# A change to a kernel

A Trainium2 kernel in Tile for eight cores. Each change is traced through the code before it is run; then its result is given, and at the end why.

## The inputs

From the reference program:

~~~python
D_MODEL = 1024
BATCH = 1
SEQ = 1024
DEPTH = 1
N_HEADS = 16
HEAD_DIM = 64
MIX_WIDTH = N_HEADS * HEAD_DIM
N_MIXERS = 2
SB_Q_BLOCK = 128
MOBA_BLOCK = 256
MOBA_TOPK = 3
MOBA_Q_CHUNK = 32
REL_BUCKETS = 32
REL_MAX_DIST = 128
LN_EPS = 1e-5
DEEPNORM_ALPHA = (2.0 * DEPTH) ** 0.25
DEEPNORM_BETA = (8.0 * DEPTH) ** -0.25
NEG_INF = -1e30
kernel_name = "hybrid_stickbreak_moba_deepnorm"
_drawn_inputs = setup_float32
def setup_float32(seed: int = 0) -> dict:
    key = jax.random.key(0)
    kx, kin, kout, kg, kb, kr = jax.random.split(key, 6)
    x = jax.random.normal(kx, (BATCH, SEQ, D_MODEL), jnp.float32)
    w_in = jax.random.normal(kin, (DEPTH, D_MODEL, 4 * MIX_WIDTH), jnp.float32) * D_MODEL ** -0.5
    w_out = (jax.random.normal(kout, (DEPTH, MIX_WIDTH, D_MODEL), jnp.float32)
             * MIX_WIDTH ** -0.5 * DEEPNORM_BETA)
    ln_g = 1.0 + 0.02 * jax.random.normal(kg, (DEPTH, D_MODEL), jnp.float32)
    ln_b = 0.02 * jax.random.normal(kb, (DEPTH, D_MODEL), jnp.float32)
    rel_table = 0.2 * jax.random.normal(kr, (REL_BUCKETS, N_HEADS), jnp.float32)
    return {"x": x, "w_in": w_in, "w_out": w_out, "ln_g": ln_g, "ln_b": ln_b,
            "rel_table": rel_table}
def setup_float32(seed=0):
    import zlib
    import numpy as np
    out = dict(_drawn_inputs(seed))
    spreads = {}
    factors = {}
    for name, (base, spread) in spreads.items():
        noise = np.random.default_rng([zlib.crc32(name.encode()), seed]).standard_normal(out[name].shape)
        drawn = base * np.exp(spread * noise) if base else spread * noise
        out[name] = __import__('jax').numpy.asarray(drawn.astype(out[name].dtype))
    for name, factor in factors.items():
        out[name] = (out[name] * factor).astype(out[name].dtype)
    return out
def setup_inputs():
    return {k: jnp.asarray(v).astype(jnp.bfloat16) for k, v in setup_float32(0).items()}
~~~

## The kernel

This version passes the check below.

~~~python
from contextlib import ExitStack
import concourse.bass as bass
import concourse.tile as tile
from concourse import mybir
from concourse.kernels.custom_comms.operand import DstId, remote_transfer
from concourse.libnrt import PhysicalAddress, logical_to_physical_core_id
from concourse.replica_groups import get_dma_mask_from_physical
F32 = mybir.dt.float32
BF = mybir.dt.bfloat16
AF = mybir.ActivationFunctionType
ALU = mybir.AluOpType
ET = mybir.EngineType
ALPHA = 2.0 ** 0.25
EPS = 1e-5
CORES = [list(range(8))]
GROUPS = [(256, 512), (0, 256), (768, 1024), (512, 768)]
def input_shard_spec():
    return {}
def kernel(tc, ins, outs):
    nc = tc.nc
    x, w_in, w_out = ins["x"], ins["w_in"], ins["w_out"]
    out = outs[0]
    PS = bass.MemoryType.PSUM
    NG = len(GROUPS)
    with ExitStack() as es:
        cp = es.enter_context(tc.tile_pool(name="const", bufs=1))
        wp = es.enter_context(tc.tile_pool(name="work", bufs=1))
        ep = es.enter_context(tc.tile_pool(name="wexp", bufs=7))
        pp = es.enter_context(tc.tile_pool(name="psum", bufs=1, space=PS))
        uid = [0]
        def bank(i, shape, dt, name):
            uid[0] += 1
            return pp.tile(shape, dt, name=f"{name}{uid[0]}", offset=2048 * i)
        es.enter_context(tc.manual_schedule(engines={ET.PE, ET.Activation, ET.Pool, ET.SP, ET.DVE}))
        ident = cp.tile([128, 128], BF, name="ident")
        negone = cp.tile([128, 128], BF, name="negone")
        negtri = cp.tile([128, 128], BF, name="negtri")
        ones1 = cp.tile([128, 128], BF, name="ones1")
        nhalf = cp.tile([128, 1], F32, name="nhalf")
        warm = cp.tile([128, 512], BF, name="warm")
        nc.vector.memset(warm[:], 0.0)
        nc.vector.memset(ones1[:], 1.0)
        nc.vector.memset(negone[:], -1.0)
        nc.vector.memset(nhalf[:], -0.5)
        nc.gpsimd.affine_select(out=ident[:], in_=ones1[:], pattern=[[1, 128]], base=0,
                                channel_multiplier=-1, compare_op=ALU.is_equal, fill=0.0)
        nc.gpsimd.affine_select(out=negtri[:], in_=negone[:], pattern=[[-1, 128]], base=0,
                                channel_multiplier=1, compare_op=ALU.is_ge, fill=0.0)
        big = cp.tile([128, 4, 128], BF, name="big")
        keep = cp.tile([128, 4, 128], BF, name="keep")
        nc.vector.memset(big[:], 1e30)
        nc.gpsimd.affine_select(out=keep[:], in_=big[:], pattern=[[0, 4], [1, 128]], base=0,
                                channel_multiplier=-1, compare_op=ALU.is_gt, fill=0.0)
        wps = bank(0, [128, 512], F32, "wps")
        for _ in range(5):
            nc.tensor.matmul(wps[:], lhsT=warm[:, :128], rhs=warm[:], start=True, stop=True)
        xs = wp.tile([128, 2, 1024], BF, name="xs")
        xo = wp.tile([96, 1024], BF, name="xo")
        w = wp.tile([128, 4, 8, 128], BF, name="w")
        wo = wp.tile([128, 8, 1024], BF, name="wo")
        wv = w_in[0].rearrange("(c p) (t e) -> t p c e", p=128, t=4)
        dma = nc.sync.dma_start
        for r in range(2):
            dma(out=xs[:, r, :], in_=x[0][128 * r:128 * r + 128])
        pid = nc.sync.partition_id()
        apid = nc.scalar.partition_id()
        for i, (eng, p) in enumerate(((nc.scalar, apid), (nc.scalar, apid), (nc.sync, pid))):
            eng.dma_start(out=xo[32 * i:32 * i + 32, :], in_=x[0][bass.ds(p * 32 + 256 * (i + 1), 32), :])
        def load_w(t):
            dma(out=w[:, t], in_=wv[t][:, :, bass.ds(pid * 128, 128)])
        load_w(0)
        load_w(1)
        split = []
        for a, b in GROUPS:
            rows = (b - a) // 8
            split.append((rows, 128 // rows))
        avg, tot = {}, {}
        for rows, nq in sorted(set(split)):
            m = cp.tile([128, 128], F32, name=f"avg{nq}")
            for q in range(nq):
                sl = m[:, rows * q:rows * (q + 1)]
                nc.vector.tensor_scalar(sl, ident[:, 0:rows], 1.0 / nq, None, ALU.mult)
                for k in range(1, nq):
                    nc.vector.scalar_tensor_tensor(sl, ident[:, rows * k:rows * (k + 1)], 1.0 / nq, sl,
                                                   ALU.mult, ALU.add)
            avg[nq] = m
            tot[nq] = cp.tile([128, 128], F32, name=f"tot{nq}")
            nc.vector.tensor_scalar(tot[nq][:], m[:], nq / 1024.0, None, ALU.mult)
        mine, ev, ob, og = [], [], [], []
        for (a, b), (rows, nq) in zip(GROUPS, split):
            mine.append(wp.tile([128, 8, rows], BF, name=f"mine{a}"))
            ev.append(wp.tile([128, 8, rows], BF, name=f"ev{a}"))
            ob.append(wp.tile([128, 1024 // nq], BF, name=f"ob{a}"))
            og.append(wp.tile([rows, 8, 1024], BF, name=f"og{a}"))
        out_sems = [[2 * g + 1] for g in range(NG)]
        for g in range(NG):
            out_sems[g].append(2 * NG + 3 + g)
        mx = wp.tile([128, 96, 8], BF, name="mx")
        xg = [wp.tile([128, 256, 8], BF, name=f"xg{i}") for i in range(3)]
        cc = es.enter_context(tc.collective(replica_groups=CORES, sems=3 * NG + 5,
                                            shared_outs=[t[:] for t in ev + og + xg]))
        xT = [wp.tile([128, 4, 256], BF, name=f"xT{i}") for i in range(2)]
        qT = wp.tile([128, 1024], BF, name="qT")
        kT = wp.tile([128, 1024], BF, name="kT")
        gT = wp.tile([128, 1024], F32, name="gT")
        V = wp.tile([128, 8, 128], BF, name="V")
        nacc, nz = [0], [0]
        acc_at = [4]
        deferred = []
        def flush(n=1):
            for _ in range(min(n, len(deferred))):
                deferred.pop(0)()
        def acc_tile(shape, name):
            nacc[0] += 1
            return bank(acc_at[0] + nacc[0] % 2, shape, F32, name)
        def transpose_rb(r):
            cols = slice(128 * r, 128 * r + 128)
            for hf in range(2):
                pT = bank(4 + 2 * r + hf, [128, 4, 128], BF, "pT")
                for i in range(4):
                    dc = 4 * hf + i
                    nc.tensor.transpose(pT[:, i, :], xs[:, r, 128 * dc:128 * dc + 128], ident[:])
                (nc.vector.tensor_copy if hf == 0 else nc.scalar.copy)(xT[hf][:, :, cols], pT[:])
        def transpose_own():
            for hf in range(2):
                pT = bank(2 + hf, [128, 4, 96], BF, "pO")
                for i in range(4):
                    dc = 4 * hf + i
                    nc.tensor.transpose(pT[:, i, :], xo[:, 128 * dc:128 * dc + 128], ident[0:96, 0:96])
                (nc.vector.tensor_copy if hf == 0 else nc.scalar.copy)(
                    mx[:, :, 4 * hf:4 * hf + 4], pT[:].rearrange("p d r -> p r d"))
            incs = []
            for i in range(3):
                incs.append(cc.remote_dma_broadcast_einops(
                    xg[i][:].rearrange("p (r j) d -> p r (j d)", r=8),
                    mx[:, 32 * i:32 * i + 32, :].rearrange("p j d -> p (j d)"),
                    remote_sem=cc.sems[2 * NG + i], repeat="R p f -> S p R f"))
            for i in range(3):
                cc.wait_inc(cc.sems[2 * NG + i], incs[i], acquire=[xg[i][:]])
        def xcols(p, dc):
            return xT[dc // 4][:, dc % 4, :] if p == 0 else xg[p - 1][:, :, dc]
        def xblock(r, dc):
            p, o = r // 2, r % 2
            return xT[dc // 4][:, dc % 4, 128 * o:128 * o + 128] if p == 0 else xg[p - 1][:, 128 * o:128 * o + 128, dc]
        def proj_T(t, dst, scale, p):
            acc = acc_tile([128, 256], "acc")
            for dc in range(8):
                nc.tensor.matmul(acc[:], lhsT=w[:, t, dc, :], rhs=xcols(p, dc), start=dc == 0, stop=dc == 7)
            nc.vector.tensor_scalar(dst[:, 256 * p:256 * p + 256], acc[:], scale, None, ALU.mult)
            flush()
        def proj_V(p):
            acc = acc_tile([128, 2, 128], "accv")
            for i in range(2):
                for dc in range(8):
                    nc.tensor.matmul(acc[:, i, :], lhsT=xblock(2 * p + i, dc), rhs=w[:, 2, dc, :],
                                     start=dc == 0, stop=dc == 7)
            nc.vector.tensor_scalar(V[:, 2 * p:2 * p + 2, :], acc[:], 0.5, None, ALU.mult)
            flush()
        def proj_G(p):
            proj_T(3, gT, 1.0, p)
        def proj_QK(p):
            proj_T(0, qT, 0.125, p)
            proj_T(1, kT, 1.0, p)
        def span(c, kb):
            lo = max(128 * kb, 512 * c)
            return lo, 512 * (c + 1) - lo
        sp, fold = {}, {}
        def softplus_steps(c, slots, at=None):
            work = []
            for kbs in slots:
                zt = bank((0, 2, 6)[nz[0] % 3] if at is None else at, [128, 2, 512], F32, "zs")
                nz[0] += 1
                off = 0
                for kb in kbs:
                    lo, n = span(c, kb)
                    for h in range(2):
                        nc.tensor.matmul(zt[:, h, off:off + n], lhsT=kT[64 * h:64 * h + 64, 128 * kb:128 * kb + 128],
                                         rhs=qT[64 * h:64 * h + 64, lo:lo + n], start=off == 0, stop=True,
                                         skip_group_check=True)
                    off += n
                work.append((kbs, zt, off))
            for kbs, zt, cols in work:
                s = wp.tile([128, 2, cols], BF, name=f"sp{c}_{kbs[0]}")
                nc.scalar.activation(s[:], zt[:, :, :cols], AF.Softplus)
                folds, off = [], 0
                for kb in kbs:
                    n = span(c, kb)[1]
                    if kb >= 4 * c:
                        nc.gpsimd.affine_select(out=s[:, :, off:off + 128], in_=s[:, :, off:off + 128],
                                                pattern=[[0, 2], [1, 128]], base=0, channel_multiplier=-1,
                                                compare_op=ALU.is_gt, fill=0.0)
                    sp[c, kb] = (s, off)
                    if kb > 0:
                        folds.append((c, kb, s, off, n))
                    off += n
                if folds:
                    deferred.append(lambda folds=folds: [fold_step(*f) for f in folds])
        def fold_step(c, kb, s, off, n):
            t = wp.tile([128, n], BF, name=f"fold{c}_{kb}")
            cols = slice(off, off + n)
            nc.vector.tensor_tensor(t[0:64, :], s[0:64, 0, cols], s[64:128, 0, cols], ALU.add)
            nc.vector.tensor_tensor(t[64:128, :], s[64:128, 1, cols], s[0:64, 1, cols], ALU.add)
            if kb < 4 * c + 3:
                prev = fold[c, kb]
                pn = prev.shape[1]
                nc.vector.tensor_tensor(t[:, n - pn:], t[:, n - pn:], prev[:], ALU.add)
            fold[c, kb - 1] = t
        transpose_rb(0)
        transpose_rb(1)
        transpose_own()
        proj_QK(0)
        nc.vector.tensor_copy(w[0:1, 2, 0, 0:1], qT[0:1, 0:1])
        load_w(2)
        load_w(3)
        dma(out=wo[:], in_=w_out[0].rearrange("(c p) f -> p c f", p=128))
        xres = []
        for a, b in GROUPS:
            rows = (b - a) // 8
            nq = 128 // rows
            xr = wp.tile([128, 1024 // nq], BF, name=f"xr{a}")
            for q in range(nq):
                dma(out=xr[rows * q:rows * (q + 1), :],
                    in_=x[0][bass.ds(pid * rows + a, rows), 1024 // nq * q:1024 // nq * (q + 1)])
            xres.append(xr)
        lngb = {}
        for rows, nq in sorted(set(split)):
            f = 1024 // nq
            lg = cp.tile([128, f], BF, name=f"lg{nq}")
            lb = cp.tile([128, f], BF, name=f"lb{nq}")
            for t, src in ((lg, ins["ln_g"]), (lb, ins["ln_b"])):
                for q in range(nq):
                    dma(out=t[rows * q:rows * (q + 1), :], in_=src[0:1, f * q:f * (q + 1)].broadcast_to([rows, f]))
            lngb[nq] = (lg, lb)
        proj_QK(1)
        proj_T(0, qT, 0.125, 2)
        softplus_steps(0, [(3, 2), (1,), (0,)])
        proj_T(1, kT, 1.0, 2)
        proj_QK(3)
        proj_V(3)
        softplus_steps(1, [(7, 6), (5,), (4,)])
        proj_V(2)
        proj_V(1)
        proj_G(3)
        softplus_steps(1, [(3,), (2,), (1,)])
        proj_G(2)
        proj_G(1)
        softplus_steps(1, [(0,)], at=0)
        gate = wp.tile([128, 1024], F32, name="gate")
        th = wp.tile([128, 1024], F32, name="th")
        def make_tanh(a, b):
            nc.scalar.activation(th[:, a:b], gT[:, a:b], AF.Tanh, scale=0.5)
        def slots(g):
            return [(g, kb) for kb in range(GROUPS[g][1] // 128 - 2, -1, -2)]
        def geometry(g, k0):
            a, b = GROUPS[g]
            res, off = [], 0
            for kb in (k0, k0 + 1):
                lo = max(128 * kb, a)
                res.append((kb, lo, b - lo, off))
                off += b - lo
            return res, off
        ne = [0]
        def logits(batch, hook=None):
            zs = []
            for g, k0 in batch:
                a, b = GROUPS[g]
                c = a // 512
                zt = bank((2, 6, 4)[ne[0] % 3], [128, 2, 512], F32, "ze")
                ne[0] += 1
                zs.append(zt)
                geo, cols = geometry(g, k0)
                for kb, lo, n, off in geo:
                    for h in range(2):
                        hp = slice(64 * h, 64 * h + 64)
                        nc.tensor.matmul(zt[:, h, off:off + n], lhsT=kT[hp, 128 * kb:128 * kb + 128],
                                         rhs=qT[hp, lo:lo + n], start=off == 0, stop=False, skip_group_check=True)
                for kb, lo, n, off in geo:
                    clo = max(lo, 128 * (kb + 1))
                    if clo < b:
                        ft = fold[c, kb]
                        co = clo - (512 * (c + 1) - ft.shape[1])
                        for h in range(2):
                            hp = slice(64 * h, 64 * h + 64)
                            nc.tensor.matmul(zt[:, h, off + clo - lo:off + n], lhsT=negone[hp, :],
                                             rhs=ft[hp, co:co + b - clo], start=False, stop=False,
                                             skip_group_check=True)
            res = []
            for (g, k0), zt in zip(batch, zs):
                a, b = GROUPS[g]
                c = a // 512
                geo, cols = geometry(g, k0)
                for kb, lo, n, off in geo:
                    st, so = sp[c, kb]
                    so += lo - span(c, kb)[0]
                    for h in range(2):
                        nc.tensor.matmul(zt[:, h, off:off + n], lhsT=negtri[:], rhs=st[:, h, so:so + n],
                                         start=False, stop=off > 0, skip_group_check=True)
                if hook is not None:
                    hook()
                wt = ep.tile([128, 2, 512], BF, name="wt", tag="wt")
                nc.scalar.activation(wt[:, :, :cols], zt[:, :, :cols], AF.Exp)
                res.append((g, k0, wt))
            return res
        oaccs = {}
        def masks(items):
            for g, k0, wt in items:
                if k0 * 128 >= GROUPS[g][0]:
                    for _, _, _, off in geometry(g, k0)[0]:
                        nc.vector.tensor_tensor(wt[:, :, off:off + 128], wt[:, :, off:off + 128], keep[:, 0:2, :],
                                                ALU.min)
        def make_gate(a, b):
            nc.vector.scalar_tensor_tensor(gate[:, a:b], th[:, a:b], 1.0, gT[:, a:b], ALU.add, ALU.mult)
        def av(items):
            for g, k0, wt in items:
                a, b = GROUPS[g]
                if g not in oaccs:
                    oaccs[g] = bank((0, 1, 0, 6)[g], [128, 256], F32, "oacc")
                oacc = oaccs[g]
                geo, _ = geometry(g, k0)
                for kb, lo, n, off in reversed(geo):
                    first = kb == b // 128 - 1
                    pieces = [(0, 128), (128, n - 128)] if kb * 128 >= a and not first else [(0, n)]
                    for po, m in pieces:
                        o = lo - a + po
                        for h in range(2):
                            nc.tensor.matmul(oacc[64 * h:64 * h + 64, o:o + m], lhsT=V[:, kb, 64 * h:64 * h + 64],
                                             rhs=wt[:, h, off + po:off + po + m], start=first, stop=kb == 0,
                                             skip_group_check=True)
                if k0 == 0:
                    send_rows(g, oacc)
        def send_rows(g, oacc):
            a, b = GROUPS[g]
            nc.vector.tensor_tensor(mine[g][:].rearrange("p s f -> p (s f)"), oacc[:, :b - a],
                                    gate[:, a:b], ALU.mult)
            inc = cc.remote_dma_broadcast_einops(ev[g][:], mine[g][:], remote_sem=cc.sems[2 * g],
                                                 rearrange="R p S f -> S p R f", local_sem=cc.sems[3 * NG + 3])
            cc.wait_inc(cc.sems[2 * g], inc, acquire=[ev[g][:]])
        ys, hs, mvs, pms, rss = {}, {}, {}, {}, {}
        def out_proj(g, bk, steps=range(8)):
            rows, nq = split[g]
            f = 1024 // nq
            if g not in ys:
                yb = bank(bk, [128, 512], F32, "y")
                ys[g], pms[g] = yb[:, :f], yb[:, f:f + 2]
            for R in steps:
                for q in range(nq):
                    nc.tensor.matmul(ys[g][rows * q:rows * (q + 1), :], lhsT=ev[g][:, R, :],
                                     rhs=wo[:, R, f * q:f * (q + 1)], start=R == 0, stop=R == 7,
                                     tile_position=(0, rows * q))
        def stats(g, how):
            a, b = GROUPS[g]
            rows, nq = split[g]
            f = 1024 // nq
            mv = cp.tile([128, 2], F32, name=f"mv{a}")
            h = wp.tile([128, f], F32, name=f"h{a}")
            if how == "act":
                nc.vector.scalar_tensor_tensor(h[:], xres[g][:], ALPHA, ys[g], ALU.mult, ALU.add,
                                               accum_out=mv[:, 0:1])
                sq = wp.tile([128, f], F32, name=f"sq{a}")
                nc.scalar.activation(sq[:], h[:], AF.Square, accum_out=mv[:, 1:2])
            else:
                nc.vector.scalar_tensor_tensor(h[:], xres[g][:], ALPHA, ys[g], ALU.mult, ALU.add)
                st = cp.tile([128, 6], F32, name=f"st{a}")
                nc.vector.bn_stats(st[:], h[:])
                nc.vector.bn_aggr(mv[:], st[:])
                nc.vector.scalar_tensor_tensor(mv[:, 1:2], mv[:, 0:1], mv[:, 0:1], mv[:, 1:2], ALU.mult, ALU.add)
            hs[g], mvs[g] = h, (mv, (avg if how == "dve" else tot)[nq])
        def row_moments(g):
            mv, m = mvs[g]
            nc.tensor.matmul(pms[g], lhsT=m[:], rhs=mv[:], start=True, stop=True)
        def scale_steps(g):
            a, b = GROUPS[g]
            lg = lngb[split[g][1]][0]
            h = hs[g]
            mu = cp.tile([128, 2], F32, name=f"mu{a}")
            nc.vector.tensor_copy(mu[:], pms[g])
            yield
            vv = cp.tile([128, 1], F32, name=f"vv{a}")
            nc.vector.scalar_tensor_tensor(vv[:], mu[:, 0:1], mu[:, 0:1], mu[:, 1:2], ALU.mult, ALU.subtract,
                                           reverse1=True)
            yield
            nc.vector.tensor_scalar(vv[:], vv[:], 0.0, EPS, ALU.max, ALU.add)
            rs = cp.tile([128, 1], F32, name=f"rs{a}")
            nc.gpsimd.tensor_tensor(rs[:], vv[:], nhalf[:], ALU.pow)
            rss[g] = rs
            yield
            nc.vector.scalar_tensor_tensor(h[:], h[:], mu[:, 0:1], lg[:], ALU.subtract, ALU.mult)
            yield
        def scale(g):
            for _ in scale_steps(g):
                pass
        def final_scale(g):
            lb = lngb[split[g][1]][1]
            nc.vector.scalar_tensor_tensor(ob[g][:], hs[g][:], rss[g][:], lb[:], ALU.mult, ALU.add)
        def part(mask, q, n):
            bits = [i for i in range(16) if mask >> i & 1]
            return sum(1 << i for i in bits[q::n])
        nparts = {}
        def own_rows(g):
            rows, nq = split[g]
            f = 1024 // nq
            for q in range(nq):
                nc.scalar.copy(og[g][:, 0, f * q:f * (q + 1)], ob[g][rows * q:rows * (q + 1), :])
        def rows_out(g, npart=1):
            (a, b), (rows, nq) = GROUPS[g], split[g]
            f = 1024 // nq
            n = nq // npart
            nparts[g] = npart
            for arm in tc.SwitchCoreId([ET.Pool, ET.SP]):
                me = arm.logical % 8
                phys = [logical_to_physical_core_id(arm.logical - me + r, arm.node_id_4) for r in range(8)]
                cores = [get_dma_mask_from_physical(p, phys[0]) for p in phys]
                dst = PhysicalAddress.from_phys(phys[0], node_id=arm.node_id_4)
                sems = [cc.sems[i] for i in out_sems[g]]
                for k in range(npart if me else 0):
                    cc.remote_dma_fused([
                        remote_transfer(dst_ids=[DstId(rid=dst.rid, pnc=dst.pnc)],
                                        dma_engine_mask=part(cores[me], q - n * k, n),
                                        remote_sem=sems[k].sem, src=ob[g][rows * q:rows * (q + 1), :],
                                        dst=og[g][:, me, f * q:f * (q + 1)])
                        for q in range(n * k, n * (k + 1))], local_sem=cc.sems[3 * NG + 4])
                if g == NG - 1:
                    cc.wait_inc(cc.sems[3 * NG + 3], NG * nc.gpsimd.remote_dma_broadcast_local_sem_inc,
                                acquire_for_writing=[t[:] for t in mine], block_collective=True)
                    if me:
                        cc.wait_inc(cc.sems[3 * NG + 4], sum(nparts.values()) * cores[me].bit_count(),
                                    acquire_for_writing=[t[:] for t in ob], block_collective=True)
                if me == 0:
                    for k in range(npart):
                        cols = slice(f * n * k, f * n * (k + 1))
                        cc.wait_inc(sems[k], sum(m.bit_count() for m in cores[1:]), acquire=[og[g][:, 1:, cols]])
                        ov = out[0, a:b, cols].rearrange("(r p) f -> p r f", p=rows)
                        dma(out=ov, in_=og[g][:, :, cols])
        A, B, C, D = [slots(g) for g in range(4)]
        w0 = logits(A + B)
        acc_at[0] = 0
        proj_G(0)
        proj_V(0)
        flush(8)
        masks(w0)
        make_tanh(0, 512)
        w1 = logits(C[:3])
        make_gate(0, 512)
        av(w0)
        masks(w1)
        make_tanh(512, 1024)
        w2 = logits([C[3], D[0], D[1]])
        make_gate(512, 1024)
        out_proj(0, 1)
        stats(0, "act")
        out_proj(1, 4)
        stats(1, "act")
        masks(w2)
        av(w1)
        av(w2[:1])
        w3 = logits(D[2:])
        row_moments(0)
        row_moments(1)
        sA, sB, sC, sD = [scale_steps(g) for g in range(4)]
        next(sA)
        next(sB)
        next(sA), next(sB)
        next(sA), next(sB)
        av(w2[1:])
        out_proj(2, 5, range(4))
        av(w3)
        out_proj(2, 5, range(4, 8))
        next(sA)
        final_scale(0)
        own_rows(0)
        rows_out(0)
        next(sB)
        final_scale(1)
        own_rows(1)
        rows_out(1)
        stats(2, "act")
        out_proj(3, 7)
        row_moments(2)
        stats(3, "act")
        next(sC)
        row_moments(3)
        next(sC), next(sC)
        next(sC)
        next(sD)
        final_scale(2)
        own_rows(2)
        rows_out(2, 2)
        next(sD), next(sD)
        next(sD)
        final_scale(3)
        own_rows(3)
        rows_out(3, 2)
~~~

## The check

Each version is built for the chip and then run in the instruction-level simulator with its race detector on. The run must end, and the outputs must be finite and agree with the reference within bounds. A version can fail by a data race, a semaphore race, a deadlock, NaN or inf, wrong values, a read of memory that it has not written, or a refusal by the build. The simulator fills memory that was never written with NaN and refuses most reads of bytes that still belong to an earlier tile. Tile gives a tile its slot at its first write; tiles of one tag take their slots in the order in which the code first writes them, while other ready work may be reordered; a deadlock over slots is found when the kernel is built.

## Change 1, to the kernel above

~~~diff
--- before.py
+++ after.py
@@ -448,44 +448,42 @@
         make_gate(512, 1024)
         out_proj(0, 1)
         stats(0, "act")
-        out_proj(1, 4)
-        stats(1, "act")
+        w3 = logits(D[2:])
+        row_moments(0)
+        out_proj(1, 4, range(4))
+        sA, sB, sC, sD = [scale_steps(g) for g in range(4)]
         masks(w2)
+        next(sA), next(sA), next(sA)
+        next(sA)
         av(w1)
         av(w2[:1])
-        w3 = logits(D[2:])
-        row_moments(0)
-        row_moments(1)
-        sA, sB, sC, sD = [scale_steps(g) for g in range(4)]
-        next(sA)
-        next(sB)
-        next(sA), next(sB)
-        next(sA), next(sB)
-        av(w2[1:])
-        out_proj(2, 5, range(4))
-        av(w3)
-        out_proj(2, 5, range(4, 8))
-        next(sA)
         final_scale(0)
         own_rows(0)
         rows_out(0)
+        out_proj(1, 4, range(4, 8))
+        stats(1, "act")
+        av(w2[1:])
+        av(w3)
+        row_moments(1)
+        out_proj(2, 5)
+        next(sB), next(sB), next(sB)
         next(sB)
+        stats(2, "act")
         final_scale(1)
+        out_proj(3, 7, range(6))
+        row_moments(2)
+        out_proj(3, 7, range(6, 8))
+        next(sC), next(sC), next(sC)
+        stats(3, "act")
         own_rows(1)
         rows_out(1)
-        stats(2, "act")
-        out_proj(3, 7)
-        row_moments(2)
-        stats(3, "act")
         next(sC)
         row_moments(3)
-        next(sC), next(sC)
-        next(sC)
-        next(sD)
+        next(sD), next(sD)
         final_scale(2)
         own_rows(2)
         rows_out(2, 2)
-        next(sD), next(sD)
+        next(sD)
         next(sD)
         final_scale(3)
         own_rows(3)
~~~

### Trace

1. Hunk by hunk (there is a single one).
 - `w3 = logits(D[2:])` and `row_moments(0)` move up in front of the group-1 projection. They touch the `ze` banks, tag `wt`, and bank 1.
 - `out_proj(1, 4)` becomes `range(4)` and later `range(4, 8)`, with `av(w1)` and `av(w2[:1])` between (bank 4).
 - All four steps of `sA`, then `final_scale(0)`, `own_rows(0)`, `rows_out(0)`, come before `av(w2[1:])` and `av(w3)`, so before `send_rows(3)`. They touch `ob`, `og` and the collective semaphores.
 - `stats(1)`, `row_moments(1)` and the `sB` steps move later. `out_proj(2, 5)` is whole again.
 - `out_proj(3, 7)` is split into `range(6)` and `range(6, 8)` around `row_moments(2)` (banks 7 and 5).
 - The `sC` and `sD` steps and `rows_out(1)` are reordered.

2. Shapes. Every group has 256 columns, so `rows` is 32, `nq` is 4 and `f` is 256. `slots` gives A = 2, 0; B = 0; C = 6, 4, 2, 0; D = 4, 2, 0. Hence `w0` has 3 tiles, `w1` 3, `w2` 3 (C's last and D's first two) and `w3` 1, ten `wt` tiles in all.

3. Does the earlier `w3` overrun the seven slots of `ep` (`bufs=7`)? `w0` takes 1 to 3, `w1` 4 to 6, and the first of `w2` takes 7. `av(w0)` stands before `w2 = logits(...)` in PE order, so its reads free three slots for tiles 8, 9 and 10. At `w3`, the live tiles are 3 + 3 + 1 = 7, because `av(w1)` has not run yet. The tenth tile takes the slot of `w0[2]`, whose last reader is `av(w0)`. The pool is exactly full, and no write waits on a later instruction.

4. Logits banks. `bank((2, 6, 4)[ne[0] % 3], ...)` with `ne` 6, 7, 8 for `w2` gives banks 2-3, 6-7, 4-5, and `ne` = 9 for `w3` gives 2-3. The earlier owner of 2-3 is `w2[0]`, last read by its `AF.Exp`, which is in front of the Exp of `w3` on ScalarE and depends on nothing after it. `y` of group 0 is in bank 1, so `w3` does not meet it.

5. Is bank 4 free for `out_proj(1, 4, range(4))`? Its last owner is `w2[2]` (4-5), read by an Exp issued before. Then the accumulation stays open across other matmuls. `start=R == 0` is issued in the first part, `stop=R == 7` in the second, and `if g not in ys` keeps the same tile. What writes between: `av(w1)` and `av(w2[:1])` into `oaccs[2]`, bank 0. The PSUM page of the Trainium skill limits a `first_mm` clear to the bank holding the output and the quadrants written, so bank 4's bits survive. Each `q` writes its own quadrant, `rows * q` = 0, 32, 64, 96, so the four groups in the bank are independent.

6. `oaccs[3]` goes to bank 6, first written in `av(w2[1:])`. The last owner is `w2[1]` (6-7), read by Exp. `y` of group 2 in bank 5 and of group 3 in bank 7 follow the same two-bank tiles, all of whose accesses are earlier. `row_moments(2)` writes `pms[2]`, columns 256 and 257 of bank 5, with `start=True`. That clears bank 5, while the open group of `out_proj(3, 7, range(6))` is in bank 7, untouched.

7. Does any `row_moments` clear a `y` still in use? Group 0: `stats(0)` precedes `row_moments(0)`. Group 1: `out_proj(1, 4, range(4, 8))`, `stats(1)`, then `row_moments(1)`. Group 2: `out_proj(2, 5)`, `stats(2)`, then it. Group 3: the second part, `stats(3)`, then it. In each case the matmul reads `mv`, to which the statistics instructions write, and shares the bank's tile with the reader of `ys[g]`, so it is ordered behind them.

8. Generator steps: four yields each. `sA` gets 3 + 1 before `final_scale(0)`. `sB` gets 3 + 1 after `row_moments(1)` and before `final_scale(1)`. `sC` gets 3 after `row_moments(2)` and 1 after `rows_out(1)`, before `final_scale(2)`. `sD` gets 2 + 1 + 1 after `row_moments(3)`, before `final_scale(3)`. No fifth `next` occurs. `rss[g]` is set in the third step, and the in-place write of `h` in the fourth always precedes `final_scale`.

9. Masks: only D's first slot qualifies (`4 * 128 >= 512`) in `w2`, and `masks(w2)` precedes `av(w2[1:])`. The slot of `w3` has `k0` = 0, below 512, so it needs none. `make_gate(512, 1024)` precedes both remaining `send_rows`.

10. Can the in-order queues of one core close a cycle? PE: `out_proj(0)`, `w3`, `row_moments(0)`, `out_proj(1)` first half, `av(w1)`, and so on. `row_moments(0)` needs the Square of `stats(0)`, which stands before the `w3` Exp on ScalarE and needs only `out_proj(0)`. VectorE: `stats(0)`, `masks(w2)`, `sA`, the `send_rows(2)` product, `final_scale(0)`. `sA` needs `row_moments(0)`, already ahead on PE. ScalarE: `own_rows(0)` waits on `final_scale(0)`, hence on `av(w2[:1])`, which uses Exps already past. The later Square of group 1 waits on PE's second half, which needs only `ev[1]`. Later, `own_rows(1)` stands behind the Square of group 3, which needs `out_proj(3)`, `ev[3]` and no `rows_out(1)`. Every edge points backward.

11. Across cores: `rows_out(0)` now comes before `send_rows(3)`. Suppose core 0 stops at `cc.wait_inc(sems[k], ...)` in front of its own group-3 send. The peers' `rows_out(0)` need `ob[0]`, which needs `ev[0]`, and in program order stand behind the sends and waits of groups 1 and 2. Core 0 issued all of those sends earlier. Peers may then stall on `ev[3]`, but their group-0 rows are already out, so core 0 proceeds and sends. `rows_out(1)` likewise may stand behind work needing `ev[3]`, but all group-3 sends are ahead of it on every core. No ring of waits appears. How the builder lowers a broadcast after a `SwitchCoreId` block is not printed.

12. Semaphore counts. `cc.sems[2 * g]` is one per group; `out_sems` gives 1, 3, 5, 7 and 11, 12, 13, 14, distinct from the input ones 8, 9, 10 and the local 15 and 16. The wait of `NG *` increments on 15 and the `sum(nparts.values())` wait on 16 both stay in `g == NG - 1`, after all four `send_rows` and all four `rows_out`. With `npart` of 1, 1, 2, 2 the sum is still 6. Moving one send past a `rows_out` mixes no increments, as they go to different semaphores.

13. Buffers: `mine`, `ev`, `ob`, `og`, `h`, `mu`, `rs` are named per group and used once, so an earlier group-0 output overwrites nothing pending. Column block 0 of `og[0]` is written by `own_rows(0)` and blocks 1 to 7 remotely, disjoint.

14. Weighing: no fault was found. The riskiest new access is the tenth `wt` tile, with seven live at once; it is closed by `av(w0)` standing before `w2 = logits([C[3], D[0], D[1]])`. The next riskiest is the group-3 broadcast after `rows_out(0)`, closed by the peers' group-0 rows depending only on earlier sends. The forecast is that the version passes.

Verdict before the run: it passes the check (chance of passing: 88 in 100).

### Result

The version passed the check.

## Why change 1 passed

A near version read memory that it had not written, or went out of bounds:

~~~text
concourse.bass_interp.WorkerFailure: Worker process crashed during simulation: 1 (exit code 1)
Worker 1 raised RuntimeError: Attempt to read data for sbuf tensor og256_167 (id: 23) accessed memory that's partially uninitialized
~~~

From that version to this one:

~~~diff
--- before.py
+++ after.py
@@ -459,8 +459,8 @@
         av(w2[:1])
         final_scale(0)
+        own_rows(0)
         rows_out(0)
         out_proj(1, 4, range(4, 8))
         stats(1, "act")
-        own_rows(0)
         av(w2[1:])
         av(w3)
@@ -471,5 +471,4 @@
         stats(2, "act")
         final_scale(1)
-        rows_out(1)
         out_proj(3, 7, range(6))
         row_moments(2)
@@ -478,4 +477,5 @@
         stats(3, "act")
         own_rows(1)
+        rows_out(1)
         next(sC)
         row_moments(3)
~~~

The change places the copy of core 0's own rows and the output DMA anew. On the arm with `me == 0`, `dma(out=ov, in_=og[g][:, :, cols])` reads all eight blocks of `og[g]`. The wait in front of it names `acquire=[og[g][:, 1:, cols]]`, so the semaphore covers blocks 1 to 7 only. Block 0 has one writer, `own_rows(g)`, and Tile derives the dependency from the order in which accesses are traced. The passing version keeps `own_rows(0)` directly before `rows_out(0)` and `own_rows(1)` directly before `rows_out(1)`, so the DMA depends on the ScalarE copies.

The near version traces `rows_out(0)` with `own_rows(0)` only after `stats(1, "act")`. The DMA then has no earlier writer of block 0, and the later copy is merely a write after a read. Its message names `og256_167`, the buffer of group 0 (`a` = 256), as "partially uninitialized": blocks 1 to 7 had a declared arrival, block 0 had none. Group 1 is reversed there in the same way, but the run stopped at `og256`, so the message says nothing of that half. The rule comes from the code together with the message. How worker 1 maps to core 0 is not printed.

On a chip. No chip run of this version is shown, and a pass in the simulator leaves that open.

The trace in hindsight. The forecast was right, but the deciding order was not checked. Step 13 says "Column block 0 of og[0] is written by own_rows(0) and blocks 1 to 7 remotely, disjoint". That is true, yet it never asks whether the copy precedes the DMA that reads all eight blocks.

Step 11 is false in "core 0 stops at `cc.wait_inc(sems[k], ...)`": that call only declares a count. Only the later DMA reading `og` waits, on SP; of the declared counts, only the two with `block_collective=True` in the last group run as waits on Pool, and they come after the group-3 send. The "waits of groups 1 and 2" in the same step hold nothing by themselves either: ahead of `rows_out(0)` only `out_proj(0, 1)` and the first half of `out_proj(1, 4, ...)` wait, for `ev[0]` and `ev[1]`, and nothing there reads `ev[2]`.

The tile, bank, yield and semaphore counts of steps 2 to 9 and 12 recount correctly. The pass settles the doubt about the seven `wt` slots, since a deadlock over slots is found when the kernel is built, and the doubt about a cycle across cores for the simulator only. Step 11 also left the broadcast's lowering open, as not printed.

To carry over. When the copy of a core's own block and the output DMA are reordered, list which blocks of the gathered buffer the `acquire=` covers, and check that the local writer of every remaining block is traced before the read.
